# A change to a kernel

A Trainium2 kernel in raw Bass. Each change is traced through the code before it is run; then its result is given, and at the end why.

## The inputs

From the reference program:

~~~python
D_MODEL = 1024
BATCH = 1
SEQ = 256
DEPTH = 2
N_MIXERS = 2
MLA_HEADS = 8
MLA_Q_RANK = 384
MLA_KV_RANK = 256
MLA_NOPE_DIM = 128
MLA_ROPE_DIM = 64
MLA_V_DIM = 128
ROPE_THETA = 10000.0
MOBA_HEADS = 8
MOBA_HEAD_DIM = D_MODEL // MOBA_HEADS
MOBA_BLOCK = 256
MOBA_TOP_K = 3
REL_BUCKETS = 32
REL_MAX_DISTANCE = 1024
D_FF = 4 * D_MODEL
Q_BLOCK = 128
RMS_EPS = 1e-6
N_MLA_LAYERS = (DEPTH + 1) // 2
N_MOBA_LAYERS = DEPTH // 2
DEPTH_2 = 1
GRID_W = 64
CTX_LEN = 256
EPS = 1e-6
NA_HEADS = 8
HEAD_DIM = 64
NA_WIDTH = NA_HEADS * HEAD_DIM
NA_ROWS = 8
NA_COLS = 16
SSD_HEADS = 8
SSD_HEAD_DIM = 64
SSD_WIDTH = SSD_HEADS * SSD_HEAD_DIM
SSD_GROUPS = 2
SSD_STATE = 128
SSD_CONV = 3
SSD_CHUNK = 128
GN = SSD_GROUPS * SSD_STATE
XBC_WIDTH = SSD_WIDTH + 2 * GN
MIX_WIDTH = NA_WIDTH + SSD_WIDTH
IN_WIDTH = 3 * NA_WIDTH + SSD_WIDTH + XBC_WIDTH + 2 * SSD_HEADS
D_FF_2 = 2816
FFN_CONV = 3
_drawn_inputs = setup_inputs
def setup_inputs(seed=0):
    out = dict(first_inputs(seed))
    for name, value in second_inputs(seed + 1).items():
        if name != "x":
            out[name + "_2"] = value
    return out
def setup_inputs(seed=0):
    import zlib
    import numpy as np
    out = dict(_drawn_inputs(seed))
    spreads = {}
    factors = {'mla_q_a_norm': 5.154,
     'mla_kv_a_norm': 3.461,
     'mla_q_nope_norm': 5.835,
     'mla_q_rope_norm': 8.0,
     'mla_k_nope_norm': 7.248,
     'mla_k_rope_norm': 8.0,
     'moba_q_norm': 8.0,
     'moba_k_norm': 8.0,
     'ctx_2': 5.284,
     'ada_b_2': 4.563,
     'norm1_w_2': 3.671,
     'rpb_2': 8.0,
     'ssd_conv_b_2': 57.518,
     'a_log_2': 3.469,
     'ssd_d_2': 64.0,
     'ssd_norm_w_2': 5.502,
     'norm2_w_2': 3.37,
     'ffn_conv_b_2': 35.345}
    for name, (base, spread) in spreads.items():
        noise = np.random.default_rng([zlib.crc32(name.encode()), seed]).standard_normal(out[name].shape)
        drawn = base * np.exp(spread * noise) if base else spread * noise
        out[name] = __import__('jax').numpy.asarray(drawn.astype(out[name].dtype))
    for name, factor in factors.items():
        out[name] = (out[name] * factor).astype(out[name].dtype)
    return out
~~~

## The kernel

This version passes the check below. Parts that the changes do not touch are left out, as marked.

~~~python
import math
from contextlib import ExitStack
import numpy as np
import concourse.bass as bass
from concourse import mybir
F32 = mybir.dt.float32
F32R = mybir.dt.float32r
I32 = mybir.dt.int32
ALU = mybir.AluOpType
ACT = mybir.ActivationFunctionType
AX = mybir.AxisListType
P = 128
T = 256
D = 1024
KD = D // P
EPS = 1e-6
H = 8
# ... lines 18 to 20 left out
NA = 512
# ... lines 22 to 30 left out
CONSTS = dict(ident=128, inv_freq=32, upto=256, since=256, after=128, before=128, ones=128, causal=384, grid=128)
# ... lines 32 to 34 left out
    at, out = 0, {}
# ... lines 36 to 45 left out
def alternate(steps):
    seq = [(0, 0), (0, 1), (1, 0)]
    for s in range(1, steps):
        seq += [(0, s + 1)] if s + 1 < steps else []
        seq.append((1, s))
# ... lines 51 to 55 left out
def plan():
    small, at = {}, 0
# ... lines 58 to 62 left out
    for name, n, units, group in GEMMS:
        first_chunk[name], first_unit[name] = chunk, unit
        if name in MLPS:
            for is_down, step in alternate(n // 2):
                if not is_down:
                    released.append(("gemm", unit + step + 1))
                elif step < n // 2 - 1:
                    down += 1
                    released.append(("down", down))
                else:
                    released.append(("small", small[MLPS[name]] + 4))
        else:
            per = units * group // max(n, 1)
            for j in range(n):
                if name == "out" and j:
                    released.append(("down", down + 1) if j == 1 else ("gemm", unit + 2 * (j - 1)))
                    down += j == 1
                elif (j + 1) % group:
                    down += 1
                    released.append(("down", down))
                else:
                    released.append(("gemm", unit + per * (j // group + 1)))
# ... lines 85 to 96 left out
    plan_, at = {}, 0
# ... lines 98 to 103 left out
ADA = ada_schedule(0, 10, 8), ada_schedule(10, 24, 8)
GC, GU, RELEASED, SU = plan()
ROOTS = [(0, 2), (2, 4), (4, 8), (24, 40), (8, 24), (40, 48), (48, 56), (0, 2), (0, 2), (8, 24), (24, 40), (0, 2), (0, 2), (0, 2), (0, 2), (0, 2), (0, 1), (1, 2)]
HI0 = dict(m0=0, h1=4, m1=8, hc=12, hx=16, yT=20, m2=22)
LO = dict(m0=4, h1=24, m1=28, hc=48, hx=52, m2=56)
LO0 = dict(mlp0=4, mlp1=28, glu=56)
HID0 = dict(mlp0=0, mlp1=16, glu=32)
RAW = ("h0", "m0", "h1", "m1")
def causal_order():
    seq = [("S", 0), ("S", 1), ("S", 2)]
    for h in range(H):
        seq.append(("P", h))
        if h + 3 < H:
            seq.append(("S", h + 3))
        seq.append(("O", h))
    seq[-3:-1] = [("P", H - 1), ("O", H - 2)]
    return seq, {x: n for n, x in enumerate(seq)}
DECAY = (1, 2, 4, 5, 7, 8, 10, 11)
SEGMENTS = [("G", 0), ("G", 1), ("K", 1), ("F", 0), ("G", 2), ("G", 3), ("F", 1), ("G", 4), ("G", 5), ("F", 2), ("G", 6),
            ("G", 7), ("F", 3)]
SEGMENT_STEP = {("K", 1): 1, **{("G", h): DECAY[h] - 2 for h in range(1, H)}, **{("F", n): 3 * n + 1 for n in range(4)}}
def grid_order():
    first = [("S", 0), ("S", 1), ("G", 0), ("S", 2)]
    steps = []
    for i in range(2 * H):
        steps.append(("P", i))
        steps.extend(x for x in SEGMENTS if SEGMENT_STEP.get(x) == i)
        if i + 3 < 2 * H:
            steps.append(("S", i + 3))
        if i - 1 in DECAY:
# ... lines 134 to 139 stand in the diff
        if kind in ("S", "P", "T"):
            units[(kind, i)] = n
            n += 1
    return first, steps, units
def spread(ap, at, n):
    dims = [list(x) for x in ap.ap]
    dims.insert(1 + at, [0, n])
    return bass.AP(ap.tensor, ap.offset, dims)
def repeated(ap, at, n):
    return bass.AP(ap.tensor, ap.offset + at, [list(ap.ap[0]), [0, n]])
def program(nc, weights, x_in, ctx_in, cols_in, rows_in, consts_in, pos_col_in, t5_pos_in, t5_cols_in, rpb_in, c_dram,
            final_dram, t5_dram, out):
    with ExitStack() as stack:
        def sbuf(name, shape, dt=F32):
            return stack.enter_context(nc.sbuf_tensor(name, shape, dt))
        def sem(name):
            return stack.enter_context(nc.semaphore(name))
        raw = sbuf("raw", [P, 2, SLOT])
        split = sbuf("split", [P, 2, 2, SLOT], F32R)
        acts = sbuf("acts", [P, 2, 2, 2048], F32R)
        x = sbuf("x", [P, 2, D])
        work = sbuf("work", [P, 6144])
        bias = sbuf("bias", [P, 4096])
        gates = sbuf("gates", [P, 2, D])
        arena = sbuf("arena", [P, 14336])
        cols = sbuf("cols", [P, CA[None]])
        rows = sbuf("rows", [P, RA[None]])
        consts = sbuf("consts", [P, KA[None]])
        stat = sbuf("stat", [P, 384])
        half = sbuf("half", [P, 48])
# ... lines 170 to 193 left out
        att = work[:, 0:4096]
        xn = view(work, 4096, 2, D)
        ada_junk = view(arena, 4096, 2, D)
        c_rows = view(arena, 10240, 2, D)
        ident = const("ident")
        q0 = view(arena, 0, 2, H * 192)
        kv = view(arena, 3072, 2, H * 256)
        qnT = view(arena, 7168, H, T)
        knT = view(arena, 9216, H, T)
        qpT = view(arena, 11264, 4, T)
        kpT = view(arena, 12288, T), view(arena, 12800, T)
        kpe2 = view(arena, 12544, 2, 128)
        proj = view(arena, 7168, 2, 704)
        in_w = view(arena, 8576, KD * 384), view(arena, 8576 + KD * 384, KD * 320)
        uq_w = [view(arena, a, 3 * 512) for a in (3072, 4608, 8576)]
        cT = gates[:, :, :].rearrange("p a b -> p (a b)")[:, 0:1280]
        posb, t5d = bias[:, 3072:3520], bias[:, 3776:3808]
        qkv = view(arena, 0, 2, 3 * D)
        q1T = view(arena, 6144, H, T)
        k1T = view(arena, 8192, H, T)
        relu_t = view(arena, 0, 2, 512)
        square_t = view(arena, 1024, 2, 512)
        ctx = view(work, 0, 2, D)
        nqk = view(arena, 0, 2, 2 * NA)
        nv = view(arena, 2048, 2, NA)
        ncv = view(arena, 3072, 2, NA)
        sz = view(arena, 4096, 2, NA)
        nqT = view(arena, 5120, 4, T), view(arena, 8192, 4, T)
        nkT = view(arena, 6144, 4, 2 * T)
        BT = view(arena, 8192, 2, 2 * T)
        CT = view(arena, 9216, 2, T)
        xsr = view(arena, 9728, 2, NA)
        cxsr = view(arena, 10752, 2, NA)
        Bcr = view(arena, 11776, 2, 2, P)
# ... lines 228 to 233 stand in the diff
        xw = view(work, 2048, 2, 2, NA)
        yrow = view(work, 4096, 2, NA)
        h0T = view(work, 5120, 2, NA)
        gact = view(arena, 1024, 2, T)
        prod_t = view(arena, 2048, 2, T)
        final = arena[:, 8192:8192 + D]
        def raw_down(d):
            at = {KF2 - 2: 6144, KF2 - 1: 7168}.get(d, 4096 + D * (d % 2))
            return arena[:, at:at + D]
        def split_down(d):
            return {KF2 - 2: acts[:, 0, :, 0:1024], KF2 - 1: acts[:, 0, :, 1024:2048]}.get(d, acts[:, 1, :, 1024:2048])
        def t5_ind(b):
            return acts[:, b % 2, :, :].rearrange("p a b -> p (a b)")[:, 0:T5N]
        def t5_unit(b, j):
            return SU["t5" + "abcd"[b]] + j
        t5_rows = bias[:, 0:T5N]
        t5w = [acts[:, 0, 1, 1024 + 224 * k:1024 + 224 * (k + 1)] for k in range(2)]
        def grid_half(which, k):
            return which if k >= 4 else 1 - which
        def grid_pair(which, k, a, n):
            return act_pair(grid_half(which, k), k, a, n)
        def act_pair(which, k, a, n):
            return tuple(acts[:, which, p, k * T + a:k * T + a + n] for p in range(2))
        kpe_zeros = sem("rotary_key_zeros")
        x_in_sb, x0_sq = sem("x_loaded"), sem("x_in_squares")
        ident_in_sb, cols_in_sb = sem("identity_loaded"), sem("cols_loaded")
        front_w = [sem(f"front_weights_loaded{i}") for i in range(8)]
        ctx_in_sb = sem("ctx_loaded")
        params_in, consts_in_sb = sem("params_loaded"), sem("consts_loaded")
        zeros_ready = sem("zero_rows_ready")
        rpb_loaded = sem("rpb_loaded")
        w_loaded = [sem(f"w_loaded{i}") for i in range(2)]
        hi_ready, lo_ready = sem("w_hi_ready"), sem("w_lo_ready")
        gemm_ready, down_used = sem("gemm_ready"), sem("chunk_used")
        out_hi, hidden_hi, glu_taps = sem("head_out_hi_ready"), sem("hidden_hi_ready"), sem("glu_outer_taps")
        down_loaded = [sem(f"glu_down_loaded{i}") for i in range(4)]
        down_gated = sem("glu_down_gated")
        down_hi, down_lo, glu_used = sem("glu_down_hi"), sem("glu_down_lo"), sem("glu_down_used")
        act_hi, act_lo = sem("activation_hi_ready"), sem("activation_lo_ready")
        final_in, c_in = sem("final_loaded"), sem("c_rows_loaded")
        t5_pos_sb, t5_inds = sem("t5_params_loaded"), sem("t5_indicators")
        t5_stored = sem("t5_rows_stored")
        t5_bias_in = sem("t5_bias_loaded")
        gemm_free = [sem(f"gemm_free{i}") for i in range(4)]
        small_ready = sem("small_ready")
        small_free = [sem(f"small_free{i}") for i in range(4)]
        dve_step, pool_step = sem("dve_step"), sem("pool_step")
        normed = sem("rows_normed")
        x_normed = [sem(f"x_normed{t}") for t in range(2)]
        x_added, x_sq = sem("gated_product_added"), sem("x_squares_summed")
        latents_normed, heads_normed = sem("latents_normed"), sem("heads_normed")
        sq_ready, sq_used = sem("squares_ready"), sem("squares_used")
        angles, rotations = sem("angles_ready"), sem("rotations_ready")
        max_ready, exp_done, probs_ready = sem("max_ready"), sem("exp_done"), sem("probs_ready")
        silu_c, squared = sem("silu_c"), sem("relu_squared")
        ada_in = [sem(f"ada_in{i}") for i in range(2)]
        ada_used, mod_ready = sem("ada_used"), sem("modulation_ready")
        means_ready, roots_ready = sem("means_ready"), sem("roots_ready")
        conv_mid, conv_act = sem("conv_centre"), sem("conv_activated")
        sp_abs, sp_exp, sp_u, sp_ln = (sem("softplus_" + n) for n in ("abs", "exp", "one_plus", "ln"))
# ... lines 294 to 299 stand in the diff
        glu_mid, glu_act = sem("glu_centre"), sem("glu_activated")
        out_ready, stored = sem("out_ready"), sem("stored")
        def gbank(u):
            return ps[u % 4]
        def sbank(u):
            return ps[4 + u % 4]
        def gemm_out(eng, u, i=None):
            eng.wait_ge(gemm_ready, u + 1 if i is None else 4 * i + (u + 1))
        def gemm_gone(eng, u):
            eng.wait_ge(gemm_free[u % 4], u // 4 + 1)
        def small_out(eng, u):
            eng.wait_ge(small_ready, u + 1)
        def small_gone(eng, u):
            eng.wait_ge(small_free[u % 4], u // 4 + 1)
        class Steps:
            def __init__(self, eng, semaphore):
                self.eng, self.sem, self.n, self.turn = eng, semaphore, 0, 0
            def step(self, ins):
                ins.then_inc(self.sem, 1)
                self.n += 1
            def settle(self):
                self.eng.wait_ge(self.sem, self.n + self.turn)
            def enter(self, i, per, first=0):
                self.turn, self.per, self.before = per * i - per * first if first else per * i, per, self.n
            def leave(self, turns):
                assert self.n == self.before + self.per
                self.turn, self.n = 0, self.before + self.per * turns
        seq_c, unit_c = causal_order()
        first_w, steps_w, unit_w = grid_order()
        def window_unit(kind, i):
            return SU["na"] + unit_w[(kind, i)]
        seg_bank, y_banks, pair_bank = (gbank(GU["out"]), (gbank(GU["out"] + 1), gbank(GU["out"] + 2)),
                                        gbank(GU["out"] + 3))
        def segment_out(eng, kind, i):
            eng.wait_ge(seg_ready, SEGMENTS.index((kind, i)) + 1)
# ... lines 335 to 344 left out
        def quarters_of(n):
            return att[:, 2048 + 512 * n:2560 + 512 * n].rearrange("p (a b) -> p a b", a=4)
# ... lines 347 to 350 left out
        def value_of(name, n, a=0, m=2):
            at = (0 if name == "hx" else 2048) + 512 * n + T * a
            return att[:, at:at + T * m]
# ... lines 354 to 454 left out
        def _(pool):
# ... lines 456 to 473 left out
            for j in range(2):
                ada_load(j, att)
            roots(7, 8)
            for j in range(2, 10):
                pool.wait_ge(ada_used, j - 1)
                ada_load(j, att)
# ... lines 480 to 497 left out
        def _(pe):
# ... lines 499 to 512 left out
            def flip(u, pieces, large=False):
                (gemm_start if large else small_start)(u)
                for at, src in pieces:
                    k, m = src.shape[0], src.shape[1]
                    ins = pe.transpose((gbank if large else sbank)(u)[0:m, at:at + k], src, ident[0:k, 0:k])
# ... lines 518 to 524 left out
            def flip_x(name, units, n, small=False):
                half, t = n // 2, n % 2
                (small_gone if small else gemm_gone)(pe, units + n)
                flip(SU[name] + n, [(P * f, x[:, t, (4 * half + f) * P:(4 * half + f + 1) * P]) for f in range(4)])
            def rows_units(c, u, kts, width, piece, lhs, group=1, i=None, pitch=0, between=None):
                pieces = range(0, width, piece)
                for g in range(group):
                    weights_in(c + g, i, pitch)
                    w = slot(c + g, kts, width)
                    for m, a in enumerate(pieces):
# ... lines 535 to 548 left out
            def project_and_flip(name, attention, to):
# ... lines 550 to 555 left out
                rows_units(c + 2, u + 2, 4, 512, 512, rows_of(1), 2,
                           between=lambda: [flip_x(to, u, n) for n in range(2)])
                for n in (2, 3):
                    flip_x(to, u, n)
            def rows_of(which, kts=0):
                return [lambda k, t=t: act_pair(which, kts + k, t * P, P) for t in range(2)]
            def cols_unit(c, u, feats, which, i=None, pitch=0, of=act_pair):
                w = slot(c, KD, 256)
                gemm_start(u, i)
                for n, (f, wh) in enumerate(zip(feats, which)):
# ... lines 566 to 579 left out
            def mlp(name, norm, steps, tiles, turns, after=None, then=None):
                c0, u0, d0 = GC[name], GU[name], SU[MLPS[name]]
                seq = alternate(steps)
# ... lines 583 to 588 left out
                def down(n, s, i=None):
# ... lines 590 to 592 left out
                    for half_ in range(2):
                        for t in range(2):
                            for k in range(tiles):
                                kt = (s % 2) * 2 + k
                                ins = product(sbank(d0 + 2 * half_ + t)[:, :], act_pair(1, kt, t * P, P),
                                              tuple(p[:, k, 512 * half_:512 * half_ + 512] for p in w),
                                              i is None and s == 0 and k == 0,
                                              i is None and s == steps - 1 and k == tiles - 1)
                            if i is None and s == steps - 1:
# ... lines 602 to 605 left out
                    if i is not None or s < steps - 1:
# ... lines 607 to 633 left out
            def causal_attention(name, scores, value, count, beside):
                for kind, h in seq_c:
# ... lines 636 to 639 left out
                    elif kind == "P":
                        pe.wait_ge(probs_ready, count + h + 1)
                        pr = att[:, 1024 + 512 * (h % 2):1024 + 512 * (h % 2) + 384]
                        flip(u, [(0, pr[:, 256:384]), (P, pr[:, 0:128]), (2 * P, pr[:, 128:256])])
                    else:
                        small_gone(pe, SU[name] + unit_c[("P", h)])
                        small_start(u)
                        pt = att[:, 2048 + 1024 * (h % 2):2048 + 1024 * (h % 2) + 384]
# ... lines 648 to 667 left out
            def latents_flip(u, fs):
                flip(u, [(T * a + P * t, proj[:, t, f * P:(f + 1) * P]) for a, f in enumerate(fs) for t in range(2)])
# ... lines 670 to 732 left out
            def beside0(kind, h):
                if (kind, h) == ("S", 2):
                    ukv_products(1, 2)
                    for u in range(4, 6):
                        gemm_gone(pe, GU["mla_ukv"] + u)
                if (kind, h) == ("O", 0):
                    ukv_products(1, 3)
                if (kind, h) == ("O", 3):
                    for u in range(6, 8):
                        gemm_gone(pe, GU["mla_ukv"] + u)
# ... lines 743 to 760 left out
            def value_products(c, t):
# ... lines 762 to 772 left out
                elif t:
# ... lines 774 to 786 left out
            def beside1(kind, h):
                if (kind, h) == ("S", 2):
                    value_products(2, 1)
                    for u in range(8, 10):
                        gemm_gone(pe, GU["qkv"] + u)
                if (kind, h) in (("O", 0), ("O", 1)):
                    value_products(3, h)
                if (kind, h) == ("O", 3):
                    for u in range(10, 12):
                        gemm_gone(pe, GU["qkv"] + u)
# ... lines 797 to 806 left out
            def gate_rows(g):
                u = GU["gates"] + g
                gemm_start(u)
                for m in range(4):
                    ins = pe.matmul(gbank(u)[:, P * m:P * m + P], repeated(modr[:, :], 16 + 24 * (g // 2) + 4 * (g % 2) + m, P),
                                    ident, start=True, stop=True)
# ... lines 813 to 859 left out
            for j in range(2):
# ... lines 861 to 863 left out
                if j == 0:
                    gemm_gone(pe, GU["dt"])
                    small_start(SU["dtrow"])
                    for n in range(4):
                        ins = pe.transpose(sbank(SU["dtrow"])[:, 16 * n:16 * n + 16], cum[:, P * n:P * n + P],
                                           ident[0:16, 0:16])
# ... lines 870 to 886 left out
            def cumulative_columns():
# ... lines 888 to 890 left out
                for n in range(4):
                    ins = pe.transpose(sbank(u)[:, 16 * n:16 * n + 16], cum[:, P * n:P * n + P], ident[0:16, 0:16])
# ... lines 893 to 896 left out
                for n, (parts) in enumerate((
                        [("after", 0), ("ones", 1)], [("before", 0)], [("after", 1)], [("before", 1), ("ones", 0)])):
                    for m, (tri, t) in enumerate(parts):
                        ins = pe.matmul(b[:, 16 * n:16 * n + 16], const(tri), dA(2 + t), start=m == 0,
                                        stop=m == len(parts) - 1)
# ... lines 902 to 933 left out
            kc, ku = GC["k"], GU["k"]
            rows_units(kc, ku, KD, 256, 256, both[:2])
            flip(SU["brow"], [(P * (2 * t + g), BT[:, g, T + t * P:T + (t + 1) * P]) for t in range(2) for g in range(2)])
            cols_unit(kc, ku + 2, (0, 1), (1, 1), of=grid_pair)
# ... lines 938 to 945 left out
            rows_units(kc + 1, ku + 3, KD, 256, 256, both[:2])
            def segment_start(kind, i):
                n = SEGMENTS.index((kind, i))
                if n:
                    pe.wait_ge(seg_free, n)
                else:
                    gemm_gone(pe, ku + 2)
            def grid_work(kind, i):
                if kind == "S":
                    u = window_unit(kind, i)
                    h, t = i // 2, i % 2
                    if i == 8:
                        pe.wait_ge(seg_free, SEGMENTS.index(("K", 1)) + 1)
# ... lines 959 to 961 left out
                elif kind == "P":
                    pe.wait_ge(probs_ready, 2 * H + i + 1)
                    pr = att[:, 1024 + 512 * (i % 2):1536 + 512 * (i % 2)]
                    flip(window_unit(kind, i), [(P * k, pr[:, P * k:P * k + P]) for k in range(4)])
                elif kind == "O":
                    a = 64 * (i % 2)
                    for t in range(2):
                        small_gone(pe, window_unit("P", 2 * i + t))
                    if i == 0:
                        gemm_gone(pe, ku + 5)
                    elif i % 2 == 0:
                        pe.wait_ge(pair_free, i // 2)
                    pt = view(att, 2048 + 1024 * (i % 2), 4, T)
                    for k in range(4):
                        val = (nv if k < 2 else ncv)[:, k % 2, i * 64:(i + 1) * 64]
                        ins = pe.matmul(pair_bank[a:a + 64, 0:T], val, pt[:, k, :], start=k == 0, stop=k == 3)
                    if i % 2:
                        ins.then_inc(pair_ready, 1)
                elif kind == "G":
                    segment_start(kind, i)
                    for d in range(2):
                        ins = pe.matmul(seg_bank[:, d * T:(d + 1) * T], repeated(ident, 8 * d + i, P),
                                        cum_rows[:, d * T:(d + 1) * T], start=True, stop=True)
                    ins.then_inc(seg_ready, 1)
                elif kind == "K":
                    segment_start(kind, i)
                    pe.wait_ge(nqk_ready, 3)
                    for at, src_ in key_pieces(i):
                        ins = pe.transpose(seg_bank[:, at:at + P], src_, ident)
                    ins.then_inc(seg_ready, 1)
                elif kind == "F":
                    t, d = i // 2, i % 2
                    segment_start(kind, i)
                    for g in range(2):
# ... lines 996 to 1015 stand in the diff
            for u in range(GU["v"], GU["v"] + 4):
                gemm_gone(pe, u)
            for u in range(2):
                small_gone(pe, SU["xsrow"] + u)
            for d in range(2):
                small_gone(pe, SU["state"] + d)
            pe.wait_ge(zeros_ready, 3)
            for kind, i in first_w:
                grid_work(kind, i)
            cols_unit(kc + 1, ku + 5, (0, 1), (1, 1), of=grid_pair)
            for kind, i in steps_w[:-1]:
                grid_work(kind, i)
            def out_chunk(g, half, ks=range(4)):
                weights_in(GC["out"] + 2 * g + half)
                w = slot(GC["out"] + 2 * g + half, 4, 512)
                for t, lhs in enumerate(rows_of(1, 4 * g)):
                    u = GU["out"] + 2 * half + t
                    if g == 0 and 0 in ks:
                        gemm_start(u)
                    for k in ks:
                        ins = product(gbank(u)[:, :], lhs(k), tuple(p[:, k, :] for p in w), g == 0 and k == 0,
                                      g == 1 and k == 3)
                    if g:
                        ins.then_inc(gemm_ready, 1)
                if g == 0 and 3 in ks:
                    ins.then_inc(down_used, 1)
            pe.wait_ge(pair_free, 3)
            pe.wait_ge(y_free, 1)
            pe.wait_ge(seg_free, len(SEGMENTS))
# ... lines 1045 to 1060 left out
            for half_ in range(2):
                for t in range(2):
# ... lines 1063 to 1065 left out
                    pe.matmul(sbank(u)[:, :], ident, x[:, t, 512 * half_:512 * half_ + 512], start=True, stop=False)
# ... lines 1067 to 1098 left out
        def _(act):
# ... lines 1100 to 1105 left out
            def copy(out_, in_, scale=None):
                if scale is None:
                    return act.activation(out_, in_, ACT.Copy)
                return act.activation(out_, in_, ACT.Copy, scale=scale)
            def split_hi(c, i=None, pitch=0):
# ... lines 1111 to 1113 left out
                copy(split[:, c % 2, 0, 0:n], raw[:, c % 2, 0:n]).then_inc(hi_ready, 1)
# ... lines 1115 to 1119 left out
            def empty(u, dst, n=512, scale=None, a=0):
                gemm_out(act, u)
                src = gbank(u)[:, a:a + n]
                copy(dst, src, scale).then_inc(gemm_free[u % 4], 1)
            def small_empty(u, dst, n=512, scale=None):
                small_out(act, u)
                copy(dst, sbank(u)[:, 0:n], scale).then_inc(small_free[u % 4], 1)
# ... lines 1127 to 1130 left out
            def pair_empty(u, dst, scale=None):
                small_out(act, u)
                copy(dst, halves(u), scale).then_inc(small_free[u % 4], 1)
            def cols_hi(name, which=0, ns=range(4)):
                for n in ns:
                    k, t = place(name, n)
                    if which:
                        gemm_gone(act, GU[name] + n)
                    else:
                        small_gone(act, SU[name] + n)
                    copy(tokens_of(which, 0, k, t), quarters_of(n)).then_inc(act_hi, 1)
            def two_hi(name, n):
                which = grid_half(int(name == "hc"), 2 * n) if name in ("hc", "hx") else 0
                large = name in ("hc", "m2")
                (gemm_gone if large else small_gone)(act, (GU if large else SU)[name] + n)
                copy(two_of(which, 0, n), value_of(name, n)).then_inc(act_hi, 1)
# ... lines 1147 to 1149 left out
            def x_squares(units, ns, small=False, gated=None):
                for n in ns:
                    if gated is None:
                        (small_gone if small else gemm_gone)(act, units + n)
# ... lines 1154 to 1158 left out
            def norm_second_tile(root):
                act.wait_ge(roots_ready, root)
                copy(xn[:, 1, :], x[:, 1, :], stat[:, 1:2]).then_inc(x_normed[1], 1)
# ... lines 1162 to 1167 left out
            def project_and_cols(name, to):
# ... lines 1169 to 1172 left out
                cols_hi(to)
                used(GC[name] + 3)
                x_squares(GU[name], range(2, 4))
            def mlp(name, steps, turns, hidden, beside=None, peel=0):
                c0, seq = GC[name], alternate(steps)
# ... lines 1178 to 1196 left out
            def latents_out(u, first, count):
                small_out(act, u)
                for f in range(count):
                    k = first + f
                    ins = copy(cT[:, k * T:(k + 1) * T], sbank(u)[:, f * T:(f + 1) * T], col("c_norm", k, 1))
                ins.then_inc(small_free[u % 4], 1)
            def in_rows(part_, width):
                for t in range(2):
                    u = GU["mla_in"] + 2 * part_ + t
                    gemm_out(act, u)
                    copy(proj[:, t, QR * part_:QR * part_ + width], gbank(u)[:, 0:width], stat[:, t:t + 1])\
                        .then_inc(gemm_free[u % 4], 1)
            def squared_rows(n, u, dst):
# ... lines 1210 to 1212 left out
                act.activation(att[:, 512 * (n % 2):512 * (n % 2) + 512], gbank(u)[:, :], ACT.Square).then_inc(sq_ready, 1)
                copy(dst, gbank(u)[:, :]).then_inc(gemm_free[u % 4], 1)
# ... lines 1215 to 1238 left out
            copy(kpT[0][0:64], sbank(SU["kpe"])[0:64, 0:T])
            copy(kpT[1][64:128], sbank(SU["kpe"])[64:128, 0:T]).then_inc(small_free[SU["kpe"] % 4], 1)
# ... lines 1241 to 1250 left out
            def causal_attention(name, count, beside):
                def probabilities(h):
                    b = h % 2
                    act.wait_ge(max_ready, count + h + 1)
                    for tile, a, n in ((1, 0, 256), (0, 256, 128)):
                        ins = act.activation(att[:, 1024 + 512 * b + a:1024 + 512 * b + a + n],
                                             att[:, 512 * b + a:512 * b + a + n], ACT.Exp,
# ... lines 1258 to 1260 left out
                def transposed(h):
                    u = SU[name] + unit_c[("P", h)]
                    small_empty(u, att[:, 2048 + 1024 * (h % 2):2048 + 1024 * (h % 2) + 384], 384)
                def head_out(h):
                    u = SU[name] + unit_c[("O", h)]
                    small_out(act, u)
                    copy(acts[:, 1, 0, h * T:(h + 1) * T], sbank(u)[:, 0:T]).then_inc(out_hi, 1)
# ... lines 1268 to 1285 left out
            def square_relu(name, beside=None, peel=0):
                def hidden(s, i=None):
# ... lines 1288 to 1293 left out
                    copy(hi, square_t[:, s % 2, :]).then_inc(hidden_hi, 1)
# ... lines 1295 to 1308 left out
            with act.Fori(0, 2) as i:
                for j in range(4):
                    used(c0 + j, i, 4)
                    for m in range(j - 1, j + 1) if j % 2 else ():
# ... lines 1313 to 1315 left out
                        act.activation(att[:, 512 * (m % 2):512 * (m % 2) + 512], gbank(u)[:, :], ACT.Square,
                                       scale=stat[:, m % 2:m % 2 + 1]).then_inc(sq_ready, 1)
                        copy(qkv[:, m % 2, bass.ds(i * 1024 + 512 * (m // 2), 512)], gbank(u)[:, :],
# ... lines 1319 to 1369 left out
            for j in range(4):
# ... lines 1371 to 1378 left out
                for n in (2 * j, 2 * j + 1):
                    u, y, m = conv_units[n]
                    gemm_gone(act, u)
# ... lines 1382 to 1389 left out
            for n, dst in enumerate((xsr[:, 0], xsr[:, 1], cxsr[:, 0], cxsr[:, 1])):
                small_empty(SU["xsrow"] + n, dst)
            used(GC["z"])
            used(GC["z"] + 1)
            for t in range(2):
                u = GU["z"] + t
                gemm_out(act, u)
                act.activation(sz[:, t, :], gbank(u)[:, :], ACT.Silu).then_inc(gemm_free[u % 4], 1)
            small_empty(SU["brow"], Bcr[:, :, :, :].rearrange("p a b c -> p (a b c)"))
            def context_keys(j):
                u = GU["k"] + 3 * j + 2
                gemm_out(act, u)
                copy(nkT[:, 2 * j:2 * j + 2, T:2 * T], gbank(u)[:, :].rearrange("p (a b) -> p a b", a=2))\
                    .then_inc(gemm_free[u % 4], 1)
            context_keys(0)
            used(GC["k"])
            for d in range(2):
                small_empty(SU["state"] + d, h0T[:, d, :])
            for n in range(2):
                u = SU["nq"] + n
                small_out(act, u)
                copy(pair(nqT[0], n)[0:64], halves(u)[0:64], 0.125)
                copy(pair(nqT[1], n)[64:128], halves(u)[64:128], 0.125).then_inc(small_free[u % 4], 1)
            pair_empty(SU["nk"], pair(nkT, 0))
            def pair_out(p):
                act.wait_ge(pair_ready, p + 1)
                copy(acts[:, 1, 0, p * T:(p + 1) * T], pair_bank[:, 0:T]).then_inc(out_hi, 1)
            for i in range(2 * H + 1):
                if i < 2 * H:
                    u = window_unit("S", i)
                    act.wait_ge(max_ready, 2 * H + i + 1)
# ... lines 1421 to 1426 stand in the diff
                    act.activation(E[h % 2], E[h % 2], ACT.Exp).then_inc(seg_exp, 1)
                if i == 1:
                    context_keys(1)
                if i == 14:
                    pair_out(2)
                if i:
                    h, t = (i - 1) // 2, (i - 1) % 2
                    u = window_unit("P", i - 1)
                    small_out(act, u)
                    copy(view(att, 2048 + 1024 * (h % 2), 4, T)[:, :, t * P:(t + 1) * P], halves(u, 4, P))\
                        .then_inc(small_free[u % 4], 1)
                if i == 2:
                    segment_out(act, "K", 1)
                    copy(pair(nkT, 1), seg_bank[:, :].rearrange("p (a b) -> p a b", a=2)).then_inc(seg_free, 1)
                if i in (6, 10):
                    pair_out(i // 4 - 1)
                if i == 12:
                    used(GC["k"] + 1)
            pair_out(3)
            used(GC["out"])
            for n in range(2):
                u = window_unit("T", n)
                small_out(act, u)
                for a in range(2):
                    k = 4 + 2 * n + a
                    ins = copy(acts[:, 1, 0, k * T:(k + 1) * T], sbank(u)[:, T * a:T * (a + 1)],
                               col("ssd_norm", 2 * n + a, 1))
                ins.then_inc(act_hi, 1)
            used(GC["out"] + 1)
            used(GC["out"] + 2)
# ... lines 1457 to 1461 left out
            def down_weights(d, i=None):
# ... lines 1463 to 1466 left out
                copy(split_down(d if i is None else 0)[:, 0, :], raw_down(d if i is None else d % 2)).then_inc(down_hi, 1)
            down_weights(0)
            def glu(s, i=None):
# ... lines 1470 to 1483 left out
                copy(acts[:, 1, 0, T * (s % 4):T * (s % 4) + T], prod_t[:, b, :]).then_inc(hidden_hi, 1)
# ... lines 1485 to 1500 left out
        def _(v):
# ... lines 1502 to 1504 left out
            def means_of(at, widths):
# ... lines 1506 to 1512 left out
                roots.append((at, a))
# ... lines 1514 to 1595 left out
            def add_units(units, ns, small=False, gate=None):
                free, bank = (small_free, sbank) if small else (gemm_free, gbank)
                for n in ns:
# ... lines 1599 to 1603 left out
                    else:
                        tm = att[:, 512 * n:512 * (n + 1)]
                        v.tensor_tensor(tm, bank(u)[:, :], gates[:, gate, 512 * half:512 * (half + 1)], ALU.mult)\
                            .then_inc(free[u % 4], 1)
                for n in ns:
                    (small_gone if small else gemm_gone)(v, units + n)
                if gate is not None:
                    for n in ns:
                        half, t = n // 2, n % 2
                        dst = x[:, t, 512 * half:512 * (half + 1)]
                        v.tensor_tensor(dst, dst, att[:, 512 * n:512 * (n + 1)], ALU.add).then_inc(x_added, 1)
# ... lines 1615 to 1621 left out
            def project_and_cols(name, to, gain):
# ... lines 1623 to 1626 left out
                for n in range(2):
                    cols_scale(to, n, gain)
                used(c + 2)
                for n in range(2):
                    cols_lo(to, n)
                add_units(u, range(2, 4))
                for n in range(2, 4):
                    cols_scale(to, n, gain)
                for n in range(2, 4):
                    cols_lo(to, n)
                used(c + 3)
            def mlp(name, steps, hidden, beside):
                c0, seq = GC[name], alternate(steps)
# ... lines 1640 to 1709 left out
            for u in range(2):
                gemm_gone(v, GU["mla_in"] + u)
# ... lines 1712 to 1715 left out
            for u in range(2, 4):
                gemm_gone(v, GU["mla_in"] + u)
# ... lines 1718 to 1726 left out
            kt = [view(att, 2048 + 64 * k, 2, 32) for k in range(4)]
            for k, (a, r) in enumerate(((0, 0), (1, 1), (1, 0), (0, 1))):
# ... lines 1729 to 1739 left out
            tm = [view(att, 2048 + 512 * k, 2, 8, 32) for k in range(4)]
            def scale_q_rope():
                v.wait_ge(roots_ready, 4)
                for u in range(2):
                    gemm_gone(v, GU["mla_uq"] + u)
# ... lines 1745 to 1749 left out
            def scale_q_nope(t):
                if t == 0:
                    v.wait_ge(roots_ready, 5)
                    for u in range(2, 6):
                        gemm_gone(v, GU["mla_uq"] + u)
# ... lines 1755 to 1759 left out
            def rotate_q(t):
                settle()
                for k, (a, r) in enumerate(((0, 0), (1, 1), (1, 0), (0, 1))):
# ... lines 1763 to 1771 left out
            def scale_k_nope(c):
                v.wait_ge(roots_ready, 6 + c)
                for u in range(2 * c, 2 * c + 2):
                    gemm_gone(v, GU["mla_ukv"] + u)
# ... lines 1776 to 1778 left out
            def head_squares(n):
# ... lines 1780 to 1782 left out
                sq = att[:, 512 * t:512 * t + 512].rearrange("p (a b) -> p a b", a=heads_)
                v.tensor_reduce(stat[:, at:at + heads_], sq, AX.X, ALU.add).then_inc(sq_used, 1)
# ... lines 1785 to 1811 left out
            def causal_attention(name, scale, bias_of, count, beside=None):
                def logits(h):
# ... lines 1814 to 1816 left out
                    lg = att[:, 512 * b:512 * b + 384]
# ... lines 1818 to 1820 left out
                    step(v.tensor_reduce(stat[:, 57 + 2 * b:58 + 2 * b], lg[:, 0:256], AX.X, ALU.max, negate=True))
                    v.tensor_reduce(stat[:, 56 + 2 * b:57 + 2 * b], lg[:, 256:384], AX.X, ALU.max, negate=True)\
                        .then_inc(max_ready, 1)
                def normalise(h):
# ... lines 1825 to 1828 left out
                    pr = att[:, 1024 + 512 * b:1024 + 512 * b + 384]
# ... lines 1830 to 1861 left out
            def ada_rows(layer, n):
                if n == 5 and layer == 0:
                    v.wait_ge(silu_c, 1)
                for j, t, which in ADA[layer].get(n, ()):
# ... lines 1866 to 1871 left out
                    ins = v.tensor_tensor_reduce(out=ada_junk[:, t, :], accum_out=modr[:, f:f + 1], scale=1.0, scalar=0.0,
                                                 in0=(bias if layer else att)[:, 2048 * (j % 2) + D * t:2048 * (j % 2) + D * (t + 1)],
# ... lines 1874 to 1913 left out
            def heads_scaled(n):
                v.wait_ge(roots_ready, 10 + n)
                for u in range(4 * n, 4 * n + 4):
                    gemm_gone(v, GU["qkv"] + u)
# ... lines 1918 to 1925 left out
            for i in range(2):
                for j in range(4):
                    used(GC["qkv"] + 4 * i + j)
                    for m in range(j - 1, j + 1) if j % 2 else ():
                        v.wait_ge(sq_ready, 4 * i + 11 + m)
                        sq = att[:, 512 * (m % 2):512 * (m % 2) + 512].rearrange("p (a b) -> p a b", a=4)
                        at = 8 + 16 * i + 8 * (m % 2) + 4 * (m // 2)
                        v.tensor_reduce(stat[:, at:at + 4], sq, AX.X, ALU.add).then_inc(sq_used, 1)
# ... lines 1934 to 1981 left out
            for g in range(4):
                gemm_gone(v, GU["gates"] + g)
# ... lines 1984 to 2039 left out
            def rotate(n):
# ... lines 2041 to 2043 left out
                tm = [view(att, 1024 * (n % 2) + 256 * k, heads_, 32) for k in range(4)]
                for k, (a, r) in enumerate(((0, 0), (1, 1), (1, 0), (0, 1))):
# ... lines 2046 to 2052 left out
                gemm_gone(v, u)
# ... lines 2054 to 2089 left out
            for t in range(2):
                small_gone(v, SU["xsrow"] + t)
                step(v.tensor_tensor(heads(yrow[:, t, :]), heads(xsr[:, t, :]), spread(row("ssd_d"), 1, 64), ALU.mult))
# ... lines 2093 to 2108 left out
            def window_logits(i):
# ... lines 2110 to 2114 left out
                v.tensor_reduce(stat[:, 56 + b:57 + b], sbank(u)[:, :], AX.X, ALU.max, negate=True)\
                    .then_inc(max_ready, 1)
            def window_normalise(i):
# ... lines 2118 to 2121 left out
                pr = att[:, 1024 + 512 * b:1536 + 512 * b]
                v.tensor_scalar(pr, pr, stat[:, 64 + b:65 + b], None, ALU.mult).then_inc(probs_ready, 1)
            def pair_lo(p):
                v.wait_ge(out_hi, 2 * H + p + 1)
                v.tensor_tensor(acts[:, 1, 1, p * T:(p + 1) * T], pair_bank[:, 0:T],
                                acts[:, 1, 0, p * T:(p + 1) * T].bitcast(F32), ALU.subtract)\
                    .then_inc(pair_free, 1)
            parts = ((0, 256, 0, 0), (256, 384, 128, 1), (384, 512, 256, 0), (512, 768, 256, 1))
            def decay(h):
# ... lines 2131 to 2137 left out
                for n, (a, e, src, t) in enumerate(parts):
# ... lines 2139 to 2146 left out
            def matrix(h):
                v.wait_ge(seg_exp, h + 1)
                if h >= 2:
                    v.wait_ge(y_used, h - 1)
                for n, (a, e, src, t) in enumerate(parts):
                    c = 96 + 16 * t + h if n < 2 else 96 + 16 * t + 8 + h
                    ins = v.scalar_tensor_tensor(Wm[:, h % 2, a:e], E[h % 2][:, a:e], stat[:, c:c + 1],
# ... lines 2154 to 2158 left out
            def carried_rows(n):
                t, d = n // 2, n % 2
                tm = arena[:, 1024:1536]
# ... lines 2162 to 2166 left out
                v.wait_ge(seg_free, SEGMENTS.index(("F", n)) + 1)
                settle()
                step(v.tensor_tensor(yrow[:, t, :], yrow[:, t, :], tm, ALU.add))
            def gated_rows(t):
                v.wait_ge(y_ready, t + 1)
                settle()
                v.tensor_tensor(yrow[:, t, :], y_banks[t][:, :], yrow[:, t, :], ALU.add).then_inc(y_free, 1)
                v.wait_ge(y_free, t + 1)
                step(v.tensor_tensor(yrow[:, t, :], yrow[:, t, :], sz[:, t, :], ALU.mult))
            def rows_means():
                settle()
                for t in range(2):
                    sum_squares(yrow[:, t, :], att[:, 512 * t:512 * (t + 1)], t)
                settle()
                means_of(0, [(2, NA)])
            def rows_scaled():
                v.wait_ge(roots_ready, len(roots))
                for t in range(2):
                    ins = v.tensor_scalar(yrow[:, t, :], yrow[:, t, :], stat[:, t:t + 1], None, ALU.mult)
                    if t:
                        ins.then_inc(normed, 1)
                    else:
                        step(ins)
            v.wait_ge(rpb_loaded, 16)
            for i in range(2 * H + 1):
                if i < 2 * H:
                    window_logits(i)
                if i:
                    window_normalise(i - 1)
                if i % 3 == 0 and 3 <= i <= 12:
                    carried_rows(i // 3 - 1)
                if i in DECAY:
                    decay(DECAY.index(i))
                if i - 1 in DECAY:
# ... lines 2201 to 2210 stand in the diff
            pair_lo(3)
            rows_scaled()
            used(GC["out"])
            for n in range(2):
                u, at = window_unit("T", n), (4 + 2 * n) * T
                v.wait_ge(act_hi, HI0["yT"] + n + 1)
                for a in range(2):
                    ins = v.scalar_tensor_tensor(acts[:, 1, 1, at + a * T:at + (a + 1) * T], sbank(u)[:, a * T:(a + 1) * T],
                                                 col("ssd_norm", 2 * n + a, 1),
                                                 acts[:, 1, 0, at + a * T:at + (a + 1) * T].bitcast(F32),
                                                 ALU.mult, ALU.subtract)
                    if a == 0:
                        step(ins)
                ins.then_inc(small_free[u % 4], 1)
            used(GC["out"] + 1)
            for n in range(2):
                add_units(GU["out"], (n,), gate=0)
            used(GC["out"] + 2)
            for n in range(2, 4):
                add_units(GU["out"], (n,), gate=0)
            def down_low(d, i=None):
                k, w = 0 if i is None else i, split_down(d if i is None else 0)
                v.wait_ge(down_hi, 4 * k + (d + 1))
                v.tensor_tensor(w[:, 1, :], raw_down(d if i is None else d % 2), w[:, 0, :].bitcast(F32), ALU.subtract)\
                    .then_inc(down_lo, 1)
            def gate_down(s, i=None):
                k, w = 0 if i is None else i, raw_down(s if i is None else s % 2)
                if i is None and s >= KF2 - 2:
                    v.wait_ge(down_loaded[2 + s % 2], 16)
                else:
# ... lines 2241 to 2316 left out
def constants():
# ... lines 2318 to 2324 left out
    put("ident", np.eye(P))
# ... lines 2326 to 2338 left out
def kernel(**inputs):
# ... lines 2340 to 2350 left out
    def mlp(layer):
        parts = (chunks(g["mlp_w_in"][layer], KD, 256), chunks(g["mlp_w_out"][layer], 2, D))
        return np.stack([parts[down][step] for down, step in alternate(FF // 256)])
# ... lines 2354 to 2410 left out
    t5_cols[:, :, 64] = np.append(t5_thresholds()[1:], 1.0)
# ... lines 2412 to 2435 left out
        return nc.dram_tensor(name, a.shape, mybir.dt.from_np(a.dtype), kind="ExternalInput").ap()
# ... lines 2437 to 2446 left out
~~~

## The check

Each version is built for the chip and then run in the instruction-level simulator with its race detector on. The run must end, and the outputs must be finite and agree with the reference within bounds. A version can fail by a data race, a semaphore race, a deadlock, NaN or inf, wrong values, a read of memory that it has not written, or a refusal by the build. The simulator fills memory that was never written with NaN and refuses most reads of bytes that still belong to an earlier tile.

## Change 1, to the kernel above

~~~diff
--- before.py
+++ after.py
@@ -134,6 +134,8 @@
             steps.append(("Y", DECAY.index(i - 1)))
         if i % 2 == 0 and i:
             steps.append(("O", i // 2 - 1))
+        if i - 2 in DECAY[1::2]:
+            steps.append(("X", DECAY.index(i - 2) // 2))
     steps.append(("O", H - 1))
     units, n = {}, 0
     for kind, i in first + steps + [("T", 0), ("T", 1)]:
@@ -228,6 +230,7 @@
         cbm = view(arena, 12288, 2, 768)
         cum, cum_rows = arena[0:16, 13824:14336], arena[:, 13824:14336]
         tmp = lambda k: arena[:, 12288 + 64 * k:12352 + 64 * k]
+        yt = lambda p: (arena if p % 2 else att)[:, 768:1024]
         E = (work[:, 0:768], arena[:, 0:768])
         Wm = view(arena, 10752, 2, 768)
         xsT = view(work, 4096, 4, 2 * T)
@@ -294,6 +297,7 @@
         a_exp, dA_ready, ecum_ready = sem("a_exp"), sem("dA_ready"), sem("exp_cum")
         xw_ready, seg_exp = sem("xw_ready"), sem("seg_exp")
         seg_ready, seg_free = sem("segment_ready"), sem("segment_free")
+        yt_out = sem("turned_state_pair_copied")
         y_ready, y_free = sem("state_rows_ready"), sem("state_rows_free")
         pair_ready, pair_free = sem("head_pair_ready"), sem("head_pair_free")
         w_mat, y_used, nqk_ready = sem("mask_matrix_ready"), sem("mask_matrix_used"), sem("nqk_rotated")
@@ -996,20 +1000,26 @@
                         ins = pe.matmul(seg_bank[:, g * 256:(g + 1) * 256], CT[:, g, t * P:(t + 1) * P],
                                         h0T[:, d, g * 256:(g + 1) * 256], start=True, stop=True)
                     ins.then_inc(seg_ready, 1)
-                else:
+                elif kind == "X":
                     if i == 0:
                         for u in (ku + 3, ku + 4):
                             gemm_gone(pe, u)
+                    pe.wait_ge(yt_out, i + 1)
+                    for t in range(2):
+                        ins = pe.transpose(y_banks[t][:, i * P:(i + 1) * P], yt(i)[:, t * P:(t + 1) * P], ident)
+                        if i == H // 2 - 1:
+                            ins.then_inc(y_ready, 1)
+                else:
+                    a, wm = 64 * (i % 2), Wm[:, i % 2, :]
+                    if i == 0:
+                        gemm_gone(pe, ku + 5)
+                    elif i % 2 == 0:
+                        pe.wait_ge(yt_out, i // 2)
                     pe.wait_ge(w_mat, i + 1)
-                    wm = Wm[:, i % 2, :]
-                    for t, parts in enumerate(([(0, 0), (384, 0), (512, 1)], [(128, 0), (256, 1), (640, 1)])):
-                        for m, (at, tile) in enumerate(parts):
-                            ins = pe.matmul(y_banks[t][:, i * 64:(i + 1) * 64], wm[:, at:at + P],
-                                            xsr[:, tile, i * 64:(i + 1) * 64], start=m == 0, stop=m == 2)
-                        if i == H - 1:
-                            ins.then_inc(y_ready, 1)
-                    if i < H - 1:
-                        ins.then_inc(y_used, 1)
+                    for m, (tile, at, to, n) in enumerate(((0, 0, 0, T), (0, 384, 0, P), (1, 256, P, P), (1, 512, 0, T))):
+                        ins = pe.matmul(pair_bank[a:a + 64, T + to:T + to + n], xsr[:, tile, i * 64:(i + 1) * 64],
+                                        wm[:, at:at + n], start=m == 0, stop=m == 3)
+                    ins.then_inc(y_used, 1)
             for u in range(SU["nq"], SU["nq"] + 2):
                 small_gone(pe, u)
             small_gone(pe, SU["nk"])
@@ -1421,6 +1431,10 @@
                     act.activation(att[:, 1024 + 512 * (i % 2):1536 + 512 * (i % 2)], sbank(u)[:, :], ACT.Exp,
                                    bias=stat[:, 56 + i % 2:57 + i % 2], accum_out=stat[:, 60 + i % 2:61 + i % 2])\
                         .then_inc(small_free[u % 4], 1)
+                if i - 3 in DECAY[1::2]:
+                    p = DECAY.index(i - 3) // 2
+                    act.wait_ge(y_used, 2 * p + 2)
+                    copy(yt(p), pair_bank[:, T:2 * T]).then_inc(yt_out, 1)
                 if i - 1 in DECAY:
                     h = DECAY.index(i - 1)
                     act.wait_ge(seg_free, SEGMENTS.index(("G", h)) + 1)
@@ -2201,10 +2215,8 @@
                     matrix(DECAY.index(i - 1))
                 if i == 13:
                     used(GC["k"] + 1)
-                if i == 14:
-                    gated_rows(0)
-                if i == 16:
-                    gated_rows(1)
+                if i in (15, 16):
+                    gated_rows(i - 15)
                 if i in (6, 10, 15):
                     pair_lo(i // 4 - 1)
             rows_means()
~~~

### Trace

**1. Hunks.**
- `grid_order`: adds ("X", 0..3) at the steps where `i - 2` is in (2, 5, 8, 11).
- Buffers: `yt(p)` is `att[:, 768:1024]` for even p and `arena[:, 768:1024]` for odd p.
- Semaphore: `yt_out` is new.
- PE: "Y" now writes the transposed head into `pair_bank[a:a+64, T:2T]` and always increments `y_used`. "X" transposes `yt(i)` into `y_banks[t]`, and X3 raises `y_ready`.
- ACT: at `i` = 5, 8, 11, 14 it copies `pair_bank[:, T:2T]` into `yt(p)`.
- DVE: `gated_rows(0)` and `gated_rows(1)` run at 15 and 16.

**2. PE order by hand.** `DECAY = (1, 2, 4, 5, 7, 8, 10, 11)` gives these tails:
- step 2: Y0, O0
- step 3: Y1
- step 4: P4, F1, S7, O1, X0
- step 5: P5, G4, S8, Y2
- step 6: P6, G5, S9, Y3, O2
- step 7: X1
- step 8: Y4, O3
- step 9: Y5
- step 10: O4, X2
- step 11: Y6
- step 12: Y7, O5
- step 13: X3
- step 14: O6

O7 remains the last entry, so `steps_w[:-1]` still drops only that one.

**3. Are the products the same?** The old pieces were t=0: (0, tile 0), (384, tile 0), (512, tile 1); and t=1: (128, tile 0), (256, tile 1), (640, tile 1). The new list covers columns 0:256 from tile 0, 384:512 from tile 0 into the first half, 256:384 from tile 1 into the second, and 512:768 from tile 1 into both. Swapping the operands yields [64 features, 256 tokens]. Two heads fill 128 partitions, and X turns each [128, 128] block back into columns `i * P`. The values agree.

**4. Accumulation bits.** O and Y share one bank on the same partitions, and each begins with `start=True`. The Trainium skill's PSUM page says such a start clears the bits over the whole bank in the written quadrants. Each group is four consecutive PE matmuls with none of the other group inside, and Y's first matmul covers all 256 columns. No open sum is broken.

**5. `yt` storage.** `E[0]` is `work[:, 0:768]`, `E[1]` is `arena[:, 0:768]`, and the carried rows' `tm` starts at arena 1024. Window probabilities start at att 1024. So columns 768:1024 meet none of these users. The copy of `yt(2)` waits `y_used >= 6` (Y5, step 9), later on PE than X0 at step 4. X waits for `yt_out`, so its source is written. `rows_means` writes `att[:, 0:1024]` after `y_ready`, hence after X2.

**6. Waits and deadlock.**
- X0 at step 4 needs the ACT copy at i=5, which needs Y1 and the maximum of S5 (PE step 2).
- X3 needs the copy at ACT i=14. That follows Y7 and P12, while S14 was issued at step 11.
- `gated_rows(0)` needs X3. O6 then needs `pair_lo(2)`, behind it on DVE at i=15, which in turn needs `pair_out(2)` of ACT i=14.

No cycle appears. `matrix(h)` waits `y_used >= h - 1`, still Y(h-2), so `Wm` reuse holds. The increments of `yt_out`, `y_used` and `y_ready` each come from one engine.

**7. Does anything keep the new copy apart from O writes in `pair_bank`?** For p=0, ACT executes `act.wait_ge(y_used, 2 * p + 2)`, value 2, met by Y1 at PE step 3. It then reads `pair_bank[:, T:2 * T]`. PE goes on to O1 at step 4, which writes `pair_bank[64:128, 0:T]`.

O1's printed waits are `small_gone` for P2 and P3. ACT releases those at i=3 and i=4, before the copy at i=5. O1 is odd, so it has no `pair_free` wait. The `yt_out` wait belongs to X0, which stands after O1. In the other direction, ACT before the copy needs S5 and `y_used` 2, both from PE steps 2 and 3.

Thus neither engine's wait orders O1 with the copy, and both become eligible close together: once P3 is evacuated, ACT does the S5 exponential and then the copy while PE reaches O1.

**8. Do disjoint columns save it?** The bytes differ, 0:256 against 256:512. But 512 fp32 columns make one 2 KiB bank, and partitions 64 to 127 are common to both. The skill's PSUM page states that a TensorE write and a ScalarE read of one bank and quadrant collide even at disjoint columns, without hardware arbitration, and must be guarded by bank. This is a bank conflict.

**9. The opposite pair: Y writes against the head-pair readers.** `pair_out(0)` on ACT i=6 waits `pair_ready` 1 (O1) and reads columns 0:T after copying P5. PE's Y2 comes after P5 in step 5 and waits `yt_out` 1 and `w_mat` 3. Neither says that `pair_out(0)` is over.

Y3 at step 6 waits `w_mat` 4. On DVE at i=6, `matrix(3)` produces it and is followed directly by `pair_lo(0)`, which reads `pair_bank[:, 0:T]`. The `pair_free` wait is only in O2, after Y3. But P6, at the head of step 6 and so before Y3, waits for `window_normalise(6)`, which DVE runs at i=7, so Y3's writes are ordered after that DVE read. Before the change Y wrote `y_banks`, and only O wrote this bank inside the loop, with `pair_free` guarding its reuse.

**10. Remaining places.** Y0's `gemm_gone(pe, ku + 5)` covers the earlier tenant of the bank, and Y2, Y4, Y6 wait `yt_out` 1, 2, 3 before overwriting columns T:2T. `y_banks` 0 and 1 are separate banks: X3 signals each, and `gated_rows` reads each after its signal. The final waits before `out_chunk` stay, though lines 1045 to 1060 are left out. Operands are legal: 64-partition outputs start at 0 or 64, and ACT reads PSUM into SBUF.

**11. Weighing.** Values, storage and progress hold. What fails is exclusivity of `pair_bank`: the copy at ACT i=5 against O1 is met first, then Y2 against `pair_out(0)`. The forecast is a data race in the form of a PSUM bank conflict. The remaining doubt is whether the detector counts disjoint columns of one bank.

Verdict before the run: it fails with a data race (chance of passing: 13 in 100).

### Result

The version failed with a data race.

~~~text
PsumBankConflict: PSUM bank conflict (core 0): Activation READ(bank0) and the earlier PE WRITE(bank0) both use PSUM bank 0, partitions 64-95, and nothing orders them: the earlier instruction is PE instruction #4128 and engine Activation is only synchronized with PE instructions through #4117.
Prior Instruction I-4029 :  PE Matmult out=[dt.float32@bank0_set+32768:[[512, 64], [1, 256]]] in=[dt.float32@work_set+3840:[[6144, 128], [1, 256]], dt.float32@arena_set+3648:[[14336, 128], [1, 64]]] start_tensor_calc=False stop_tensor_calc=True tile_size=(128, 64) tile_position=(0, 64)  update:S[head_pair_ready]++1
Current Instruction I-5926 : ACT Activation wait:S[mask_matrix_used]>=2 out=[dt.float32@work_set+768:[[6144, 128], [1, 256]]] in=[dt.float32@bank0_set+256:[[512, 128], [1, 256]], 0, 1, 0] func=ActivationFunctionType.Copy  update:S[turned_state_pair_copied]++1
~~~

## Trying a fix

Steps 7 and 8 found it: ACT I-5926, waiting `mask_matrix_used` (`y_used`) 2, reads bank0 columns 256:512; PE I-4029, #4128, is O1, beyond synchronized #4117. Step 9 lists a sibling conflict, Y2 against `pair_out(0)`. Moving Y to spare `y_banks` columns removes all, since only Y and X write there.

~~~diff
--- before.py
+++ after.py
@@ -1002,7 +1002,4 @@
                     ins.then_inc(seg_ready, 1)
                 elif kind == "X":
-                    if i == 0:
-                        for u in (ku + 3, ku + 4):
-                            gemm_gone(pe, u)
                     pe.wait_ge(yt_out, i + 1)
                     for t in range(2):
@@ -1013,11 +1010,13 @@
                     a, wm = 64 * (i % 2), Wm[:, i % 2, :]
                     if i == 0:
-                        gemm_gone(pe, ku + 5)
+                        for u in (ku + 3, ku + 4):
+                            gemm_gone(pe, u)
                     elif i % 2 == 0:
                         pe.wait_ge(yt_out, i // 2)
                     pe.wait_ge(w_mat, i + 1)
-                    for m, (tile, at, to, n) in enumerate(((0, 0, 0, T), (0, 384, 0, P), (1, 256, P, P), (1, 512, 0, T))):
-                        ins = pe.matmul(pair_bank[a:a + 64, T + to:T + to + n], xsr[:, tile, i * 64:(i + 1) * 64],
-                                        wm[:, at:at + n], start=m == 0, stop=m == 3)
+                    for t, parts in enumerate(([(0, 0), (384, 0), (512, 1)], [(128, 0), (256, 1), (640, 1)])):
+                        for m, (at, tile) in enumerate(parts):
+                            ins = pe.matmul(y_banks[t][a:a + 64, 3 * P:4 * P], xsr[:, tile, i * 64:(i + 1) * 64],
+                                            wm[:, at:at + P], start=m == 0, stop=m == 2)
                     ins.then_inc(y_used, 1)
             for u in range(SU["nq"], SU["nq"] + 2):
@@ -1435,5 +1434,7 @@
                     p = DECAY.index(i - 3) // 2
                     act.wait_ge(y_used, 2 * p + 2)
-                    copy(yt(p), pair_bank[:, T:2 * T]).then_inc(yt_out, 1)
+                    for t in range(2):
+                        ins = copy(yt(p)[:, t * P:(t + 1) * P], y_banks[t][:, 3 * P:4 * P])
+                    ins.then_inc(yt_out, 1)
                 if i - 1 in DECAY:
                     h = DECAY.index(i - 1)
~~~

X0 to X2 fill columns 0:384, leaving 384:512 for each pair until X3 follows the last copy. Each copy follows both Y heads; `yt_out` holds X and the next Y pair. O again owns `pair_bank`. Y0 takes the earlier-tenant waits. Six matmuls per head and two ACT copies preserve values and signal counts. Buffer users or waits in left-out lines remain the main risk, so passing is likely. Chance of passing: 85 in 100.

The patched version passed the check.

The run confirms that this placement passes, though the patched version was not run on a chip. The patch cures the fault and closes the conflict of step 9 with it; no run tested either alone. It gives up the change's four products per head, two of 256 columns and two of 128, for six of 128 columns, and one ACT copy for two. "only Y and X write there" holds just inside the loop: `out_chunk` later writes through `gbank(u)`, banks that include `y_banks`.

## Why change 1 failed

The deciding rule, from the PSUM page of the Trainium skill, is that a bank and quadrant must be guarded across engines even where columns differ. Before the change "Y" wrote `y_banks`, so inside the loop the head products had `pair_bank` to themselves, and `pair_free` guarded its reuse. On a chip the page reports error 1004 and corrupted reads for such an overlap.

The trace in hindsight. Steps 7 and 8 decided it and hold. The report settles the doubt left in step 11: the detector does count disjoint columns of one bank. Step 9's further conflict, Y2 against `pair_out(0)`, follows from the printed waits but was not run to a report. The patched version does not have it, since its "Y" no longer writes `pair_bank`.

To carry over. When a change parks a new product in spare columns of a PSUM bank that already has writers and readers, list every pair of accesses by different engines to the same bank and quadrant, the reads of the new product included, and find what orders each pair, because disjoint columns in one bank and quadrant still conflict.
